# A change to a kernel

A Trainium2 kernel in raw Bass. Each change is traced through the code before it is run; then its result is given, and at the end why.

## The inputs

From the reference program:

~~~python
D_MODEL = 1024
BATCH = 1
SEQ = 128
DEPTH = 1
DEC_BATCH = 1
DEC_SEQ = 1024
PAST_LEN = 256
GRID_W = 64
D_MIX = D_MODEL
POOL_W = D_MIX // 2
POOL_WINDOWS = (2, 4, 8, 16)
N_POOL_GROUPS = 4
POOL_GROUP_DIM = POOL_W // N_POOL_GROUPS
MLSTM_W = D_MIX - POOL_W
MLSTM_HEADS = 4
MLSTM_HEAD_DIM = MLSTM_W // MLSTM_HEADS
QK_CONV_W = 3
CHUNK = 64
D_FF = 2816
N_GATE_COLS = 4 * MLSTM_HEADS
IN_COLS = POOL_W + 4 * MLSTM_W + N_GATE_COLS
ALPHA = (2.0 * DEPTH) ** 0.25
BETA = (8.0 * DEPTH) ** -0.25
LN_EPS = 1e-5
kernel_name = 'hybrid_pool_mlstm_diffusion_step'
_drawn_inputs = setup_inputs
def setup_inputs(seed: int = 0) -> dict:
    key = jax.random.key(seed)
    ks = jax.random.split(key, 26)
    f32 = jnp.float32
    def nrm(k, shape, s):
        return jax.random.normal(k, shape, f32) * s
    H, DH = MLSTM_HEADS, MLSTM_HEAD_DIM
    gate_base = jnp.array([0.0, 3.0, 0.0, 3.0], f32)[None, :, None]
    return {
        'x_prompt': nrm(ks[0], (BATCH, SEQ, D_MODEL), 1.0),
        'x_sample': nrm(ks[1], (DEC_BATCH, DEC_SEQ, D_MODEL), 1.0),
        'c': nrm(ks[2], (DEC_BATCH, D_MODEL), 1.0),
        'state_C': nrm(ks[3], (DEC_BATCH, DEPTH, 2, H, DH, DH), DH ** -0.5),
        'state_n': nrm(ks[4], (DEC_BATCH, DEPTH, 2, H, DH), 0.5),
        'state_m': nrm(ks[5], (DEC_BATCH, DEPTH, 2, H), 1.0),
        'c_ctx': nrm(ks[6], (D_MODEL,), 1.0),
        'w_ada': nrm(ks[7], (DEPTH, D_MODEL, 6 * D_MODEL), D_MODEL ** -0.5),
        'b_ada': nrm(ks[8], (DEPTH, 6 * D_MODEL), 0.02),
        'w_in': nrm(ks[9], (DEPTH, D_MODEL, IN_COLS), D_MODEL ** -0.5),
        'b_gates': (gate_base + nrm(ks[10], (DEPTH, 4, H), 0.5)).reshape(DEPTH, N_GATE_COLS),
        'w_qk_conv': nrm(ks[11], (DEPTH, QK_CONV_W, 2 * MLSTM_W), QK_CONV_W ** -0.5),
        'hn_g': 1.0 + nrm(ks[12], (DEPTH, MLSTM_W), 0.05),
        'w_pool': nrm(ks[13], (DEPTH, N_POOL_GROUPS, POOL_GROUP_DIM, POOL_GROUP_DIM), POOL_GROUP_DIM ** -0.5),
        'pool_scale': 1.0 + nrm(ks[14], (DEPTH, POOL_W), 0.05),
        'w_out': nrm(ks[15], (DEPTH, D_MIX, D_MODEL), BETA * D_MIX ** -0.5),
        'ln1_g': 1.0 + nrm(ks[16], (DEPTH, D_MODEL), 0.05),
        'ln1_b': nrm(ks[17], (DEPTH, D_MODEL), 0.02),
        'w_up': nrm(ks[18], (DEPTH, D_MODEL, 2 * D_FF), D_MODEL ** -0.5),
        'w_dw': nrm(ks[19], (DEPTH, 3, 3, D_FF), 1.0 / 3.0),
        'b_dw': nrm(ks[20], (DEPTH, D_FF), 0.02),
        'w_down': nrm(ks[21], (DEPTH, D_FF, D_MODEL), BETA * D_FF ** -0.5),
        'ln2_g': 1.0 + nrm(ks[22], (DEPTH, D_MODEL), 0.05),
        'ln2_b': nrm(ks[23], (DEPTH, D_MODEL), 0.02),
    }
def setup_inputs(seed=0):
    import zlib
    import numpy as np
    out = dict(_drawn_inputs(seed))
    spreads = {}
    factors = {'state_C': 8.0,
     'state_n': 8.0,
     'state_m': 8.0,
     'hn_g': 8.0,
     'pool_scale': 4.685,
     'ln1_b': 2.748,
     'b_dw': 8.0,
     'ln2_b': 2.913}
    for name, (base, spread) in spreads.items():
        noise = np.random.default_rng([zlib.crc32(name.encode()), seed]).standard_normal(out[name].shape)
        drawn = base * np.exp(spread * noise) if base else spread * noise
        out[name] = __import__('jax').numpy.asarray(drawn.astype(out[name].dtype))
    for name, factor in factors.items():
        out[name] = (out[name] * factor).astype(out[name].dtype)
    return out
~~~

## The kernel

This version passes the check below. Parts that the changes do not touch are left out, as marked.

~~~python
import concourse.bass as bass
from concourse import mybir
import numpy as np
from contextlib import ExitStack
F32 = mybir.dt.float32
F32R = mybir.dt.float32r
ALU = mybir.AluOpType
ACT = mybir.ActivationFunctionType
P = 128
DM = 1024
KT = DM // P
LAT, CTX = 1024, 128
T = LAT + CTX
NT = T // P
LT = NT - 1
# ... lines 16 to 18 left out
H = 4
# ... lines 20 to 28 left out
RAWN = 4
NPROJ = 16
N_ACT_TAP = 6
U_LO = 28
U_C = 2 * NPROJ
U_OUT = U_C + 2 * H
U_UP = U_OUT + NG * KT * 2
# ... lines 36 to 40 left out
V_C, V_CC, V_BADA, V_HN, V_PS, V_CONV, V_BDW, NV = 0, 8, 16, 64, 68, 72, 96, 118
# ... lines 42 to 63 left out
GATE_JOBS = {(4, 2): "gT", (6, 1): "grow", (8, 0): "mcol", (9, 2): "tok"}
# ... lines 65 to 70 left out
assert ada_done(2 * NPROJ) == N_ADA2 * KT
ADA_COLS = {min(n for n in range(3, 2 * NPROJ) if ada_done(n) >= KT * (j + 1)) + 2: j for j in range(N_ADA2)}
# ... lines 73 to 77 left out
def layer(nc, x_prompt, x_sample, c, state_C, state_n, state_m, c_ctx, w_ada, b_ada, w_in, b_gates,
          w_qk_conv, hn_g, w_pool, pool_scale, w_out, ln1_g, ln1_b, w_up, w_dw, b_dw, w_down,
          ln2_g, ln2_b, inv_count, y_prompt, y_sample, new_C, new_n, new_m, scan_rows, gate_rows, pool_out, x1_rows):
    with ExitStack() as stack, nc.allow_non_contiguous_dma(reason="normaliser column of the state, stabiliser rows"):
# ... lines 82 to 90 left out
        raw = place("raw", [P, RAWN, UC])
# ... lines 92 to 143 left out
        tok = place("tok", [P, 3, P])
# ... lines 145 to 154 left out
        kw = place("kw", [P, 2, H, P])
# ... lines 156 to 213 left out
        ps = stack.enter_context(nc.psum_tensor("ps", [P, 8, 512], F32))
        raw_in = [sem(f"raw_in{b}") for b in range(RAWN)]
# ... lines 216 to 241 left out
        pe_s, p_ready, pe_kt, kw_ready = ([sem(f"{n}{d}") for d in both] for n in ("pe_s", "p_ready", "pe_kt", "kw_ready"))
        pe_num, num_used, pe_u, u_used = ([sem(f"{n}{d}") for d in both] for n in ("pe_num", "num_used", "pe_u", "u_used"))
# ... lines 244 to 270 left out
        def x_rows(x_s, x_p, t):
            return x_s[0, t * P:(t + 1) * P, :] if t < LT else x_p[0, :, :]
        def who(t):
            return int(t >= LT)
# ... lines 275 to 282 left out
        def scan_chunks(s):
            return (s, LT - 1 - s) if s < LT else (LT, LT)
        def row0(d, ck):
            return DIR * d + ck
        def rows_of(d, ck):
            return slice(row0(d, ck), row0(d, ck) + NT * (H - 1) + 1, NT)
        NSTEP = NT
# ... lines 290 to 294 left out
        def lo_ready(n):
            pool_mix, pool_up, dve_down = U_OUT - U_LO, (U_OUT + U_UP) // 2 - U_LO, (U_UP - U_OUT) // 2 + U_LO
            if n < U_LO:
                return wlo_dve, n + 1
            if n < U_OUT:
                return wlo_pool, n - U_LO + 1
            if n < U_UP:
                return (wlo_pool, pool_mix + (n - U_OUT) // 2 + 1) if n % 2 else (wlo_dve, U_LO + (n - U_OUT) // 2 + 1)
# ... lines 303 to 313 left out
        def wait_raw_free(eng, n):
            if n >= RAWN:
                wait_lo(eng, n - RAWN)
        def h_bank(ck):
            return 5 if ck < LT else 7
        def raw_wait(eng, n):
            eng.wait_ge(raw_in[n % RAWN], 16 * (n // RAWN + 1))
        final = [(s, ck) for s in range(LT // 2, LT) for ck in scan_chunks(s)] + [(LT, LT)]
        block = stack.enter_context(nc.Block())
        @block.sync
        def _(sp):
# ... lines 325 to 336 left out
            def load_proj(n):
                wait_raw_free(sp, n)
                tile, half = proj_unit(n)
                col = proj_col(tile)
                sp.dma_start(raw[:, n % RAWN, :].rearrange("p (k n) -> p k n", k=KH),
                             proj_v[:, half * KH:(half + 1) * KH, col:col + P]
                             ).then_inc(raw_in[n % RAWN], 16)
# ... lines 344 to 347 left out
            load_proj(0)
            load_proj(1)
            for i in range(3, N_LOAD1):
                load_ada1(i)
            load_proj(2)
            load_proj(3)
# ... lines 354 to 369 left out
                sp.dma_start(pool_out[0, :, g, grp(r)], pohi[:, :].bitcast(F32)).then_inc(pohi_out, 16)
                sp.wait_ge(polo_ready, po_n + 1)
                sp.dma_start(pool_out[1, :, g, grp(r)], polo[:, :].bitcast(F32)).then_inc(polo_out, 16)
                po_n += 1
            pairs = 0
            for n in range(2 * NPROJ):
                if n + RAWN < U_OUT:
                    load_proj(n + RAWN)
                if n >= 23:
                    spill_pool()
                while pairs < N_ADA2 * KT // 2 and 2 * (pairs - 1) <= (0, 0, 2, 4, ADA_FIRST)[min(n, 4)] + ada_done(n - 1) - ADA_FIRST:
                    blk, pair = 4 + pairs // 4, pairs % 4
                    if pairs >= 2:
                        sp.wait_ge(ada_used, pairs - 1)
                    sp.dma_start(adaw[:, pairs % 2, :, :], ada_v[:, 2 * pair:2 * pair + 2, blk * AC:(blk + 1) * AC]
                                 ).then_inc(ada_in[pairs % 2], 16)
                    pairs += 1
                if n == 12:
                    sp.wait_ge(exps_ready, 1)
                    sp.dma_start(scan_rows[0], nM[:, :]).then_inc(rows_out, 16)
                    sp.dma_start(scan_rows[1], ai[:, :]).then_inc(rows_out, 16)
                    for d in both:
                        sp.dma_start(new_m[0, 0, d].rearrange("(h a) -> h a", a=1),
                                     gcol[rows_of(d, LT), 3:4]).then_inc(state_out, 16)
            def scan_load(s):
                for d in both:
                    if s >= 2:
                        sp.wait_ge(pe_num[d], 2 * (s - 1))
                    sp.dma_start(Dm[:, s % 2, d, :, :], scan_rows[0, rows_of(d, scan_chunks(s)[d]), :].partition_broadcast(P)
                                 ).then_inc(dm_in[s % 2][d], 16)
                if s < LT:
                    for d in both:
                        if s >= 1:
                            sp.wait_ge(pe_num[d], 2 * s)
                        sp.dma_start(Qa[:, d, :, :], scan_rows[1, rows_of(d, scan_chunks(s)[d]), :].partition_broadcast(P)
                                     ).then_inc(qa_in[d], 16)
            while po_n < 11:
                spill_pool()
            sp.wait_ge(rows_out, 32)
            sp.wait_ge(pe_ada, N_ADA1 + N_ADA2)
            sp.wait_ge(tok_ready, 1)
            sp.wait_ge(pool_y, 4)
            scan_load(0)
            for d in both:
                sp.dma_start(Cs[:, d, :, 0:P], state_C[0, 0, d].rearrange("h k v -> k h v")).then_inc(cs_in, 16)
                sp.dma_start(Cs[:, d, :, P:P + 1],
                             state_n[0, 0, d].rearrange("h (k a) -> k h a", a=1)).then_inc(cs_in, 16)
            while po_n < 12:
                spill_pool()
            sp.wait_ge(growT_ready, 1)
            sp.dma_start(gate_rows[0], growT[:, :]).then_inc(gate_out, 16)
            for s in range(NSTEP):
                if s + 1 < NSTEP:
                    scan_load(s + 1)
                if 2 * NPROJ + s + RAWN < U_OUT:
                    load_proj(2 * NPROJ + s + RAWN)
            def load_out(n):
                wait_raw_free(sp, n)
                j = n - U_OUT
                k, half = (j // 2) % KT, j % 2
                sp.dma_start(raw[:, n % RAWN, :], w_out[0, k * P:(k + 1) * P, half * UC:(half + 1) * UC]
                             ).then_inc(raw_in[n % RAWN], 16)
            for n in range(U_OUT, U_OUT + RAWN):
                load_out(n)
            for d in both:
                sp.wait_ge(u_used[d], 2 * NSTEP - 2)
                sp.dma_start(new_C[0, 0, d].rearrange("h k v -> k h v"), Cs[:, d, :, 0:P]).then_inc(state_out, 16)
                sp.dma_start(new_n[0, 0, d].rearrange("h (k a) -> k h a", a=1), Cs[:, d, :, P:P + 1]).then_inc(state_out, 16)
            def load_x(t):
                if t >= 4:
                    sp.wait_ge(y_out[t % 4], 16 * (t // 4))
                    sp.wait_ge(tb_ready, t - 3)
                sp.dma_start(yt[:, t % 4, :], x_rows(x_sample, x_prompt, t)).then_inc(y_in[t % 4], 16)
            def store_x1(t):
                sp.wait_ge(x1_ready, t + 1)
                sp.dma_start(x1_rows[t], yt[:, t % 4, :]).then_inc(y_out[t % 4], 16)
            for n in range(U_OUT + RAWN, U_UP):
                g, r = divmod(n - U_OUT, 2 * KT)
                if n in (U_OUT + 5, U_OUT + 6):
                    for d in both:
                        sp.wait_ge(pe_kt[d], NSTEP)
                        sp.wait_ge(pe_s[d], NSTEP)
                    row, vector = ((0, ln1_g), (1, ln1_b))[n - U_OUT - 5]
                    sp.dma_start(lnrows[:, row, :], vector[0].partition_broadcast(P)).then_inc(ln_in, 16)
                if n == U_OUT + 8:
                    for d in both:
                        sp.wait_ge(pe_u[d], 2 * NSTEP - 2)
                    sp.wait_ge(gate_out, 16)
                    load_gate_rows(sp, grows, 0, grows_in)
                if n == U_OUT + 12:
                    sp.wait_ge(mixlo_ready, NG)
                if U_OUT + 12 <= n < U_OUT + 12 + GT:
                    load_x(n - U_OUT - 12)
                if g >= 1:
                    if r == 2:
                        load_x(GT * g)
                    if r == 12:
                        store_x1(GT * g - 3)
                    if r == 14:
                        load_x(GT * g + 1)
                        store_x1(GT * g - 2)
                if g >= 2 and r == 0:
                    load_x(GT * g - 1)
                    store_x1(GT * (g - 1) - 1)
                load_out(n)
            load_x(NT - 1)
            store_x1(GT * (NG - 1) - 1)
            up_v = w_up[0].rearrange("(k p) n -> p k n", p=P)
            def load_up(i, col):
                for q in range(4):
                    if i is None:
                        wait_raw_free(sp, U_UP + q)
                    else:
                        free, count = lo_ready(U_UP + q)
                        sp.wait_ge(free, 4 * i + (count - RAWN))
# ... lines 485 to 508 left out
            for g in range(NG):
                peeled = 8 if g == 0 else 0
                for r in range(peeled):
                    load_down(r % 4, r // 2 * P, *lo_ready(U_DOWN + r - RAWN))
                for first, last in ((2, 4), (4, 6), (6, 8), (8, FT // 2)) if g == 0 else ((0, 5), (5, 6), (6, 8), (8, FT // 2)):
                    with sp.Fori(first, last) as pair:
                        for q in range(4):
                            free, count = lo_ready(U_DOWN + g * GU + 8 + q)
                            load_down(q, pair * (2 * P) + q // 2 * P, free, 4 * pair + (count - 8 - RAWN))
# ... lines 518 to 547 left out
        def _(pe):
# ... lines 549 to 657 left out
            def gate_job(kind):
# ... lines 659 to 662 left out
                elif kind == "grow":
# ... lines 664 to 667 left out
                elif kind == "mcol":
                    pe.wait_ge(mrow_ready, 1)
                    mm(ps[:, 7, 0:1], mrow[0:1, :], one11[0:1, :], start=True, stop=True).then_inc(pe_mcol, 1)
                elif kind == "tok":
# ... lines 672 to 675 left out
            def misc_job(job):
# ... lines 677 to 687 left out
                elif kind == "pool":
# ... lines 689 to 697 left out
            for n in range(4, 2 * NPROJ):
# ... lines 699 to 712 left out
            def o_unit(n, g):
                if g == 0:
                    wait_lo(pe, n)
                    if n % 2 == 0:
                        pe.wait_ge(tile_out, NPROJ - 1 if n == U_C else NPROJ + (n - U_C) // 2)
# ... lines 718 to 728 left out
            def scores(s, d):
                ck = scan_chunks(s)[d]
                if s == 0:
                    pe.wait_ge(silu_done, 2 * H)
                    pe.wait_ge(tile_out, NPROJ)
# ... lines 734 to 739 left out
            def k_transposes(s, d):
                ck = scan_chunks(s)[d]
                if d == 1:
                    pe.wait_ge(kw_ready[0], s + 1)
                elif s >= 1:
                    pe.wait_ge(kw_ready[1], s)
# ... lines 746 to 749 left out
                last.then_inc(pe_kt[d], 1)
            def numerators(s, d):
                ck = scan_chunks(s)[d]
                pe.wait_ge(p_ready[d], s + 1)
                if s < LT:
# ... lines 755 to 759 left out
                    elif s >= 1:
# ... lines 761 to 763 left out
                elif s >= 1:
                    pe.wait_ge(*((u_used[1], 2 * s) if s < LT else (num_used[1], s)))
                for pair in range(2):
                    for hh in range(2):
                        h = 2 * pair + hh
                        out = ps[:, 6 + pair, hh * (P + 1):(hh + 1) * (P + 1)]
                        last = mm(out, Dm[:, s % 2, d, h, :], v1[:, ck, h, :], start=True, stop=(s == LT))
                        if s < LT:
                            last = mm(out, Qa[:, d, h, :], Cs[:, d, h, :], start=False, stop=True)
                    last.then_inc(pe_num[d], 1)
            def updates(s, d):
                ck = scan_chunks(s)[d]
                pe.wait_ge(kw_ready[d], s + 1)
                if d == 0:
                    pe.wait_ge(num_used[1], s + 1)
                else:
                    pe.wait_ge(u_used[0], 2 * s + 2 if s < LT else 2 * s)
                for pair in range(2):
                    for hh in range(2):
                        h = 2 * pair + hh
                        last = mm(ps[:, 6 + pair, hh * (P + 1):(hh + 1) * (P + 1)], kw[:, d, h, :], v1[:, ck, h, :],
                                  start=True, stop=True)
                    last.then_inc(pe_u[d], 1)
            hT = [0]
            def h_transposes(ck):
                pe.wait_ge(hn_ready, hT[0] + 1)
                if ck < LT:
                    if hT[0]:
                        pe.wait_ge(hT_used, hT[0])
                    pe.wait_ge(kw_ready[1], final[hT[0]][0] + 2)
                else:
                    pe.wait_ge(u_used[1], 2 * NSTEP - 2)
# ... lines 796 to 799 left out
            for s in range(NSTEP):
                n = U_C + s + 1
                def slot(g):
                    if n < U_OUT:
# ... lines 804 to 807 left out
                if 1 <= s < LT:
# ... lines 809 to 818 left out
                if s != LT - 1:
# ... lines 820 to 822 left out
            updates(LT, 1)
# ... lines 824 to 834 left out
            pe.wait_ge(tile_out, NPROJ + H)
            pe.wait_ge(p_ready[1], NSTEP)
            pe.wait_ge(kw_ready[1], NSTEP)
            pe.wait_ge(hT_used, LT)
            pe.wait_ge(pool_back, 32)
            for g in range(NG):
                for k in range(KT):
                    for half in range(2):
                        n = U_OUT + (g * KT + k) * 2 + half
# ... lines 844 to 861 left out
                    if g == 0 and k == 1:
                        h_transposes(LT)
# ... lines 864 to 918 left out
            def down_mms(g, i, q_bank, kt_slot, n_slot, start, stop):
                hi_w, lo_w = dslot(n_slot)
                hi_u, lo_u = uslot(kt_slot)
                tok = slice(i * P, (i + 1) * P)
                out = ps[:, down_bank(g, 2 * i + q_bank), :]
                mm(out, hi_u[:, tok], hi_w, start=start, stop=False)
                mm(out, hi_u[:, tok], lo_w, start=False, stop=False)
                return mm(out, lo_u[:, tok], hi_w, start=False, stop=stop)
            for g in range(NG):
# ... lines 928 to 974 left out
                for i in range(GT):
                    very_last = g == NG - 1 and i == GT - 1
                    rs = range(GU - 8, GU)
                    for r in sorted(rs, key=lambda r: r % 2) if very_last else rs:
# ... lines 979 to 985 left out
                        elif i == GT - 1 and not very_last:
# ... lines 987 to 990 left out
        def _(act):
            link = chain(act, act_chain)
            fn = nc.scalar.activation
            def hi(n):
# ... lines 995 to 997 left out
                fn(whi[:, n % 2, :], raw[:, n % RAWN, :], ACT.Copy).then_inc(whi_ready, 1)
# ... lines 999 to 1009 left out
            fn(colv[:, :], ps[:, 7, 0:NV], ACT.Copy).then_inc(cols_ready, 1)
            half = NTAP * FT // 2
            def xT_evac(t):
                act.wait_ge(pe_xT, t + 1)
                fn(xT[:, :, chunk(t)], ps[:, 2 * (t % 3):2 * (t % 3) + 2, :].rearrange("p a (k n) -> p (a k) n", n=P),
                   ACT.Copy).then_inc(xT_out, 1)
            def arow_evac(j):
# ... lines 1017 to 1019 left out
                fn(arow[:, j % 2, :], ps[0:2, 6, :], ACT.Copy).then_inc(arow_ready, 1)
            def x_norm(t):
                act.wait_ge(nmr_ready, t + 1)
                fn(xt[:, t, :], xt[:, t, :], ACT.Identity, scale=rstd[:, t % 4, :], bias=nmr[:, t % 4, :]).then_inc(xn_ready, 1)
            def h1_parts(k):
# ... lines 1025 to 1027 left out
                for w, tok_ in ((0, slice(0, LAT)), (1, slice(LAT, T))):
                    last = fn(xT[:, k, tok_], xT[:, k, tok_], ACT.Identity,
                              scale=ada1p[:, 0, k, w:w + 1], bias=adaT[:, A_SH1 + k, w:w + 1])
                last.then_inc(mod_ready, 1)
                act.wait_ge(mod_ready, k + 1)
                fn(h1hi[:, k, :], xT[:, k, :], ACT.Copy).then_inc(h1hi_ready, 1)
# ... lines 1034 to 1051 left out
            fn(wg2[:, :, 0:NGATE], wgr[:, :, :], ACT.Copy).then_inc(wghi_ready, 1)
            act.wait_ge(pe_rows, 2)
            fn(dwc[:, :].rearrange("p (j n) -> p j n", j=2),
               ps[:, 7, P:3 * P].rearrange("p (j n) -> p j n", j=2)[:, :, 0:half], ACT.Copy).then_inc(cols_ready, 1)
            def po_evac(j):
# ... lines 1057 to 1061 left out
                fn(po[:, :], ps[:, 7, 0:GN], ACT.Copy, scale=colv[:, V_PS + g:V_PS + g + 1]).then_inc(po_ready, 1)
                act.wait_ge(po_ready, j + 1)
                fn(pohi[:, :], po[:, :], ACT.Copy).then_inc(pohi_ready, 1)
# ... lines 1065 to 1067 left out
            def pool_tile_out(tile):
                act.wait_ge(pe_unit, tile + 3)
                b0 = 3 * tile
                fn(qk[:, H + tile, :].rearrange("p (g n) -> p g n", g=NG), ps[:, b0:b0 + 3, 0:GN], ACT.Copy
# ... lines 1072 to 1076 left out
            def v_evac(h, part):
# ... lines 1078 to 1080 left out
                fn(v1[:, c0:c1, h, 0:P], ps[:, 7, 0:(c1 - c0) * P].rearrange("p (c n) -> p c n", n=P), ACT.Copy
                   ).then_inc(v_ready, 1)
            for n in range(4, 2 * NPROJ):
# ... lines 1084 to 1088 left out
                if n == 5:
                    act.wait_ge(f_abs, 1)
                    link(fn(Wr[:, :], lf[:, :], ACT.Exp, scale=-1.0))
                    fn(Wr[:, :], Wr[:, :], ACT.Ln, bias=1.0).then_inc(ln_ready, 1)
                hi(n + 2)
                if n % 2:
                    tile = n // 2
                    act.wait_ge(pe_unit, n + 1)
                    if tile < H:
                        dst = qk[:, H + tile, :]
                    elif tile < 2 * H:
                        dst = qk[:, tile - H, :]
                    else:
                        dst = work[:, tile % 2, :]
                        if tile >= 2 * H + 2:
                            act.wait_ge(conv_done, tile - 2 * H - 1)
                    b0 = 3 * (tile % 2)
                    j = tile - 2 * H
                    if 0 <= j < N_ACT_TAP:
                        if j < H:
                            act.wait_ge(pe_v, 3 * (j + 1))
                        else:
                            act.wait_ge(pe_pool, 3 * (j - H + 1))
                        fn(qk[:, j, :].rearrange("p (g n) -> p g n", g=NG), ps[:, b0:b0 + 3, 0:GN], ACT.Copy,
                           scale=colv[:, V_CONV + KT + j:V_CONV + KT + j + 1])
                    fn(dst.rearrange("p (g n) -> p g n", g=NG), ps[:, b0:b0 + 3, 0:GN], ACT.Copy).then_inc(tile_out, 1)
                    if 2 * H < tile < NPROJ - 1:
                        silu(tile - 2 * H - 1)
                if n == 8:
                    act.wait_ge(exps_in, 1)
                    fn(ai[:, :], nM[:, :], ACT.Exp, bias=gcol[:, 2:3])
                    fn(enm[:, :], enm[:, :], ACT.Exp)
                    fn(gcol[:, 4:5], gcol[:, 4:5], ACT.Exp)
                    fn(Wr[:, :], Ac[:, :], ACT.Exp, bias=gcol[:, 5:6]).then_inc(exps_ready, 1)
            po_evac(9)
            po_evac(10)
            silu(2 * H - 2)
            po_evac(11)
            silu(2 * H - 1)
            act.wait_ge(pe_grows, 1)
            fn(growT[:, :], ps[0:2 * KT, 6, 0:P], ACT.Copy).then_inc(growT_ready, 1)
            def d_exps(s, d):
                ck = scan_chunks(s)[d]
                act.wait_ge(dm_in[s % 2][d], 16 * (s // 2 + 1))
                if s == 0:
                    act.wait_ge(tok_ready, 1)
                for h in range(H):
                    r = row0(d, ck) + NT * h
# ... lines 1137 to 1142 stand in the diff
                act.wait_ge(h_shifted, normed[0] + 1)
                for h in range(H):
                    last = fn(hacc[:, ck, h, :], hacc[:, ck, h, :], ACT.Identity, scale=rsh[:, b, h, :], bias=nmh[:, b, h, :])
                last.then_inc(hn_ready, 1)
                normed[0] += 1
            def h_evac():
                ck = final[fin[0]][1]
                act.wait_ge(pe_hT, fin[0] + 1)
                fn(qk[:, 0:H, chunk(ck)], ps[:, h_bank(ck), :].rearrange("p (h n) -> p h n", h=H), ACT.Copy
                   ).then_inc(hT_used, 1)
                fin[0] += 1
            d_exps(0, 0)
            d_exps(0, 1)
            for s in range(NSTEP):
                n = U_C + s
                if n < U_OUT:
                    if s % 2:
                        act.wait_ge(pe_unit, n + 1)
# ... lines 1161 to 1170 stand in the diff
                    h_norm()
                for _ in done:
                    h_evac()
            h_norm()
            act.wait_ge(tile_out, NPROJ + H)
            for j in range(H):
                last = fn(work[:, j, :], work[:, j, :], ACT.Sigmoid)
            last.then_inc(sig_ready, 1)
            def mix_hi(g):
                act.wait_ge(ml_ready, g + 1)
                fn(mixhi[:, H:2 * H, grp(g)], qk[:, 0:H, grp(g)], ACT.Copy).then_inc(mixhi_ready, 1)
            def modulate2(t, bank):
                act.wait_ge(pe_yT, t + 1)
                if t >= 1:
                    act.wait_ge(h2lo_ready, t)
                w = who(t)
                for k in range(KT):
                    last = fn(hm2[:, k, :], ps[:, bank + k // 4, (k % 4) * P:(k % 4 + 1) * P], ACT.Identity,
                              scale=ada1p[:, 1, k, w:w + 1], bias=adaT[:, A_SH2 + k, w:w + 1])
                last.then_inc(hm2_act, 1)
                act.wait_ge(hm2_act, t + 1)
                fn(h2hi[:, :, chunk(t)], hm2[:, :, :], ACT.Copy).then_inc(h2hi_ready, 1)
            for g in range(NG):
                for k in range(KT):
                    for half in range(2):
                        hi(U_OUT + (g * KT + k) * 2 + half + 2)
                        r = 2 * k + half
                        if g == 0:
                            if r == 2:
                                mix_hi(0)
                            if r == 4:
                                h_evac()
                                mix_hi(1)
                            if r == 7:
                                mix_hi(2)
                    if g >= 1 and k >= 5:
                        modulate2((g - 1) * GT + k - 5, out_bank(g, 2 * GT))
            for i in range(GT):
                modulate2((NG - 1) * GT + i, out_bank(NG - 1, 2 * GT))
            def up_tile(i, first=False, last_tile=False):
                for q in range(4):
                    m = q + 2
                    act.wait_ge(raw_in[m % 4], 16 * i + 16 * (U_UP // 4 + 1 + m // 4))
                    act.wait_ge(pe_unit, 4 * i + (U_UP + q + 1))
                    fn(whi[:, m % 2, :], raw[:, m % 4, :], ACT.Copy).then_inc(whi_ready, 1)
                    if q == 1:
                        g0 = 4 if first else 0
                        if not first:
                            act.wait_ge(conv_ready, i)
                        fn(gs[:, :].rearrange("p (g n) -> p g n", g=NG), ps[:, g0:g0 + 3, 0:GN], ACT.Copy).then_inc(g_out, 1)
# ... lines 1221 to 1229 left out
            fn(growT2[:, :], ps[0:2 * KT, 7, 0:P], ACT.Copy).then_inc(growT_ready, 1)
# ... lines 1231 to 1233 left out
            def down_hi(n, m):
                act.wait_ge(raw_in[m], 16 * (n // RAWN + 1))
                act.wait_ge(pe_unit, max(U_DOWN, n - DRING + 1))
                fn(dslot(n)[0], raw[:, m, :], ACT.Copy).then_inc(whi_ready, 1)
            def us_hi(g, kt, slot):
                fn(uslot(slot)[0], u[:, kt, grp(g)], ACT.Copy).then_inc(ushi_ready, 1)
# ... lines 1240 to 1249 left out
            for g in range(NG):
# ... lines 1251 to 1255 left out
                with act.Fori(1 if g == 0 else 0, 5) as step:
                    for j in range(8):
# ... lines 1258 to 1260 left out
                        fn(dslot(n0 + r)[0], raw[:, r % 4, :], ACT.Copy).then_inc(whi_ready, 1)
                        if r % 2:
                            fn(uslot(kt0 + r // 2)[0], u[:, bass.ds(4 * step + r // 2, 1), grp(g)], ACT.Copy).then_inc(ushi_ready, 1)
        @block.gpsimd
        def _(pool):
# ... lines 1266 to 1283 left out
            for g, win in enumerate(WINDOWS):
# ... lines 1285 to 1336 left out
                link(tt(mid, res, bc(invt[:, g, 0:GRID_H].unsqueeze(2), [P, GRID_H, GRID_W]), ALU.mult))
                link(tt(res, mid, bc(invt[:, g, GRID_H:GRID_H + GRID_W].unsqueeze(1), [P, GRID_H, GRID_W]), ALU.mult))
                link(tt(bctx[:, 8:8 + CTX], ac[:, 8:8 + CTX], invt[:, g, GRID_H + GRID_W:], ALU.mult))
# ... lines 1340 to 1346 left out
            def lo(n):
                pool.wait_ge(whi_ready, n + 1)
                sub_hi(wlo[:, n % 2, :], raw[:, n % RAWN, :], whi[:, n % 2, :]).then_inc(wlo_pool, 1)
            def select(s, d):
# ... lines 1351 to 1355 left out
                if s < LT:
                    ck = scan_chunks(s)[d]
# ... lines 1358 to 1360 left out
                    tt(Qa[:, d, :, :], Qa[:, d, :, :], qk[:, 0:H, chunk(ck)], ALU.mult).then_inc(qa_ready[d], 1)
            for n in range(23, 2 * NPROJ):
# ... lines 1363 to 1371 left out
            for s in range(NSTEP):
                n = U_C + s + 2
                if n < U_OUT or n == U_OUT + 1:
                    lo(n)
                if s == LT - 1:
                    pool.wait_ge(pohi_out, 16 * 12)
                    pool.wait_ge(polo_out, 16 * 12)
                    pool.wait_ge(pe_unit, U_OUT)
# ... lines 1380 to 1388 left out
                if s + 1 < NSTEP:
# ... lines 1390 to 1404 left out
            def gain_mult(buf, t, rows, count):
                pool.wait_ge(lnorm, count)
                tt(buf[:, t % 4, :], buf[:, t % 4, :], rows[:, 0, :], ALU.mult).then_inc(g_mult, 1)
# ... lines 1408 to 1410 left out
            for g in range(NG):
# ... lines 1412 to 1414 left out
                for r in range(2 * KT):
                    n = U_OUT + g * 2 * KT + r + 2
# ... lines 1417 to 1470 left out
        def _(dve):
# ... lines 1472 to 1487 left out
            def normalise(out, buf, slot, ready, count):
                dve.wait_ge(ready, count)
                return tsc(out, buf, mv[:, slot, 0:1], rstd[:, slot, :], ALU.subtract, ALU.mult)
            def neg_mean(t):
# ... lines 1492 to 1494 left out
                stt(nmr[:, t % 4, :], mv[:, t % 4, 0:1], -1.0, rstd[:, t % 4, :], ALU.mult, ALU.mult).then_inc(nmr_ready, 1)
# ... lines 1496 to 1512 left out
            def lo(n):
                dve.wait_ge(whi_ready, n + 1)
                tt(wlo[:, n % 2, :], raw[:, n % RAWN, :], whi[:, n % 2, :].bitcast(F32), ALU.subtract).then_inc(wlo_dve, 1)
# ... lines 1516 to 1518 left out
            def ada1_acc(i):
                if i % KH == 0:
                    dve.wait_ge(ada1_in[4 + i // KH], 16)
                for w, v0 in enumerate((V_C, V_CC)):
                    src, s_col, out = adaw1[:, 4 + i // KH, i % KH, :], colv[:, v0 + i:v0 + i + 1], aacc[:, w, :]
                    if i == 0:
                        last = tsc(out, src, s_col, None, ALU.mult)
                    else:
                        last = stt(out, src, s_col, out, ALU.mult, ALU.add)
# ... lines 1528 to 1571 left out
            def gate_chain1():
# ... lines 1573 to 1575 left out
                stt(lf[:, :], fr[:, :], -1.0, fr[:, :], ALU.mult, ALU.max).then_inc(f_abs, 1)
            def gate_chain2():
# ... lines 1578 to 1580 left out
                v.tensor_tensor_scan(Bc[fw, :], onesr[fw, :], lf[fw, :], 0.0, ALU.mult, ALU.add)
                link(v.tensor_tensor_scan(Bc[bw, ::-1], onesr[bw, :], lf[bw, ::-1], 0.0, ALU.mult, ALU.add))
# ... lines 1583 to 1590 left out
            def gate_chain3():
# ... lines 1592 to 1595 left out
                for d in both:
                    first = 0 if d == 0 else LT - 1
                    link(v.tensor_copy(mrow[:, rows_of(d, first)], m0row[:, d * H:(d + 1) * H]))
                for d in both:
                    for h in range(H):
                        r = row0(d, 0) + NT * h
                        if d == 0:
                            src, dst = slice(r, r + LT - 1), slice(r + 1, r + LT)
                        else:
                            src, dst = slice(r + LT - 1, r, -1), (slice(r + LT - 2, r - 1, -1) if r else slice(LT - 2, None, -1))
# ... lines 1606 to 1608 left out
            def gate_chain4():
                dve.wait_ge(pe_mcol, 1)
                link(v.tensor_copy(gcol[:, 2:3], ps[:, 7, 0:1]))
                tsc(nM[:, :], CM[:, :], gcol[:, 2:3], -1.0, ALU.max, ALU.mult)
# ... lines 1613 to 1617 left out
            def gate_chain5():
                dve.wait_ge(pe_tok, 1)
                v.tensor_copy(tok[:, 0, :], ps[:, 7, 0:P])
                tsc(tok[:, 1, :], ps[:, 7, P:2 * P], QK_SCALE, None, ALU.mult)
                v.tensor_copy(tok[:, 2, :], ps[:, 7, 2 * P:3 * P])
# ... lines 1623 to 1625 left out
            def conv(j):
# ... lines 1627 to 1634 left out
                if j >= N_ACT_TAP:
                    link(tsc(dst, src, w[1], None, ALU.mult))
                for a in (0, 2):
                    for t0, t1 in ((0, LAT), (LAT, T)):
                        o, i_ = (slice(t0 + 1, t1), slice(t0, t1 - 1)) if a == 0 else (slice(t0, t1 - 1), slice(t0 + 1, t1))
                        last = stt(dst[:, o], src[:, i_], w[a], dst[:, o], ALU.mult, ALU.add)
# ... lines 1641 to 1643 left out
            def ada_unit(u):
# ... lines 1645 to 1650 left out
                for w, v0 in enumerate((V_C, V_CC)):
                    src, s_col, out = adaw[:, pair % 2, u % 2, :], colv[:, v0 + kk:v0 + kk + 1], aacc[:, w, :]
                    if kk == 0:
                        last = tsc(out, src, s_col, None, ALU.mult)
                    else:
                        last = stt(out, src, s_col, out, ALU.mult, ALU.add)
                if u % 2:
                    last.then_inc(ada_used, 1)
                    dve.wait_ge(ada_used, pair + 1)
                else:
                    link(last)
            h1_lo(5)
            ada_unit(0)
            h1_lo(6)
            ada_unit(1)
            h1_lo(7)
            ada_unit(2)
            ada_unit(3)
            lo(4)
            graw_evac(0)
            lo(5)
            ada_unit(4)
            graw_evac(1)
            ada_unit(5)
            graw_evac(2)
            gate_inputs()
            ada_unit(6)
            ada_unit(7)
            for n in range(4, 2 * NPROJ):
                if n == 5:
                    gate_chain1()
                if n == 7:
                    gate_chain3()
                if n == 10:
                    gate_chain5()
                if n == 5:
                    gate_chain2()
                if n + 2 < U_LO:
                    lo(n + 2)
                if n == 8:
                    gate_chain4()
                for unit in range(ada_done(n - 1), ada_done(n)):
                    ada_unit(unit)
                if n % 2 == 0 and n // 2 > 2 * H:
                    conv(n // 2 - 1 - 2 * H)
            dve.wait_ge(pe_ada, N_ADA1 + N_ADA2)
            link(ada_evac(6, A_G1, A_G2))
            tsc(ada1p[:, 1, :, :], adaT[:, A_SC2:A_SC2 + KT, :], 1.0, None, ALU.add).then_inc(ada_b, 1)
            conv(2 * H - 1)
            dve.wait_ge(tok_ready, 1)
            def head_cols(table, d, ck, shape):
                return bc(table[:, rows_of(d, ck)].unsqueeze(2), shape)
            def p_make(s, d):
                dve.wait_ge(pe_s[d], s + 1)
# ... lines 1705 to 1717 stand in the diff
                dve.wait_ge(pe_num[d], 2 * s + 2)
                acc4 = ps[:, 6:8, 0:2 * (P + 1)].rearrange("p a (h n) -> p a h n", h=2)
                rd = rden[:, :, :].rearrange("p (a h) n -> p a h n", a=2)
                den, num = acc4[:, :, :, P:P + 1], acc4[:, :, :, 0:P]
                em = tok[:, 2, rows_of(d, ck)].rearrange("p (a h n) -> p a h n", a=2, n=1)
                link(stt(rd, den, -1.0, em, ALU.mult, ALU.max))
                link(tt(rd, rd, den, ALU.max))
                link(v.reciprocal(rden[:, :, :], rden[:, :, :]))
                rb = bc(rd, [P, 2, 2, P])
                if ck not in seen:
                    seen.add(ck)
                    out = hacc[:, ck, :, :].rearrange("p (a h) n -> p a h n", a=2)
                    tt(out, num, rb, ALU.mult).then_inc(num_used[d], 1)
                    dve.wait_ge(num_used[d], s + 1)
                else:
                    tmp = tmph[:, :, :].rearrange("p (a h) n -> p a h n", a=2)
                    tt(tmp, num, rb, ALU.mult).then_inc(num_used[d], 1)
                    dve.wait_ge(num_used[d], s + 1)
                    link(tt(hacc[:, ck, :, :], hacc[:, ck, :, :], tmph[:, :, :], ALU.add))
            def u_add(s, d):
                ck = scan_chunks(s)[d]
                for pair in range(2):
                    dve.wait_ge(pe_u[d], (2 * s if s < LT else 2 * s - 2) + pair + 1)
                    for hh in range(2):
                        h = 2 * pair + hh
                        add = ps[:, 6 + pair, hh * (P + 1):(hh + 1) * (P + 1)]
                        r = row0(d, ck) + NT * h
                        if s < LT:
                            last = stt(Cs[:, d, h, :], Cs[:, d, h, :], decb[:, r:r + 1], add, ALU.mult, ALU.add)
                        else:
                            last = v.tensor_copy(Cs[:, d, h, :], add)
                    last.then_inc(u_used[d], 1)
            fin = [0, 0]
            def h_stats():
                ck = final[fin[0]][1]
                b = fin[0] % 2
                for h in range(H):
                    last = v.bn_stats(sth[:, b, h, :], hacc[:, ck, h, :])
                link(last)
                for h in range(H):
                    last = v.bn_aggr(mvh[:, b, h, :], sth[:, b, h, :])
                link(last)
                tsc(mvh[:, b, :, 1:2], mvh[:, b, :, 1:2], EPS, None, ALU.add).then_inc(hvar_ready, 1)
                fin[0] += 1
            def h_shift():
                b = fin[1] % 2
                dve.wait_ge(hrstd_ready, fin[1] + 1)
                if fin[1] >= 2:
                    dve.wait_ge(hn_ready, fin[1] - 1)
                stt(nmh[:, b, :, :], mvh[:, b, :, 0:1], -1.0, rsh[:, b, :, :], ALU.mult, ALU.mult).then_inc(h_shifted, 1)
                fin[1] += 1
            dve.wait_ge(cs_in, 64)
            for s in range(NSTEP):
                if s == LT:
# ... lines 1772 to 1781 stand in the diff
                num_evac(s, 1)
                if s < LT - 1 or s == LT:
                    u_add(s, 0)
                for _ in [ck for at, ck in final if at == s]:
                    h_stats()
            u_add(LT, 1)
            h_shift()
            def ml(g):
                dve.wait_ge(sig_ready, 1)
                dve.wait_ge(hT_used, LT if g < NG - 1 else NT)
                for h in range(H):
                    last = stt(qk[:, h, grp(g)], qk[:, h, grp(g)], colv[:, V_HN + h:V_HN + h + 1], work[:, h, grp(g)],
                               ALU.mult, ALU.mult)
                last.then_inc(ml_ready, 1)
            nst = [0]
            def residual(t, buf, tmp, rows, out_sem, out_count, used, before):
                g, i = t // GT, t % GT
                dve.wait_ge(y_in[t % 4], 16 * (t // 4 + 1 + before * times(t % 4)))
                for half in range(2):
                    dve.wait_ge(out_sem, out_count(g, i, half))
                    cols = slice(half * 512, (half + 1) * 512)
                    tt(tmp[:, cols], ps[:, (down_bank if before else out_bank)(g, 2 * i + half), :], rows[:, who(t), cols], ALU.mult).then_inc(used, 1)
                dve.wait_ge(used, 2 * (t + 1))
                link(stt(buf[:, t % 4, :], buf[:, t % 4, :], ALPHA, tmp[:, :], ALU.mult, ALU.add))
            def ln_stats(buf):
                slot = nst[0] % 4
                for b in range(2):
                    ins = v.bn_stats(stats[:, slot, 6 * b:6 * b + 6], buf[:, b * 512:(b + 1) * 512])
                link(ins)
                link(v.bn_aggr(mv[:, slot, :], stats[:, slot, :]))
                tsc(mv[:, slot, 1:2], mv[:, slot, 1:2], EPS, None, ALU.add).then_inc(var_ready, 1)
                nst[0] += 1
            def ln_norm(out, buf, j):
                return normalise(out, buf, j % 4, rstd_ready, NT + j + 1)
            dve.wait_ge(ada_b, 1)
            def res1(t):
                if t >= 1:
                    dve.wait_ge(pe_yT, t // GT * GT)
                residual(t, yt, tb, grows, pe_unit, lambda g, i, half: U_OUT + (g + 1) * KT * 2, out_used, 0)
            def norm1(t):
                ln_norm(yt[:, t % 4, :], yt[:, t % 4, :], 2 * GT * (t // GT) + t % GT).then_inc(lnorm, 1)
            def stats2(t):
                dve.wait_ge(x1_ready, t + 1)
                ln_stats(yt[:, t % 4, :])
            def norm2(t):
                if t >= 1:
                    dve.wait_ge(pe_yT, t)
                ln_norm(tb[:, :], yt[:, t % 4, :], 2 * GT * (t // GT) + GT + t % GT).then_inc(tb_ready, 1)
# ... lines 1830 to 1832 left out
            def gain_both(buf, t, rows, count, done):
                dve.wait_ge(lnorm, count)
                link(tt(buf[:, t % 4, :], buf[:, t % 4, :], rows[:, 0, :], ALU.mult))
                tt(buf[:, t % 4, :], buf[:, t % 4, :], rows[:, 1, :], ALU.add).then_inc(done, 1)
            for g in range(NG):
# ... lines 1838 to 1846 left out
                for r in range(2 * KT):
                    n = U_OUT + g * 2 * KT + r + 2
# ... lines 1849 to 1899 left out
            def up_tile(i, blk=None):
# ... lines 1901 to 1903 left out
                if blk is not None:
# ... lines 1905 to 1909 left out
                    for w in both:
                        out = aacc2[:, blk, w, :]
                        last = stt(out, adaw2[:, :], cpair[:, w:w + 1], out, ALU.mult, ALU.add)
# ... lines 1913 to 1916 left out
                step(tsc(acc[:, :], gs[:, :], taps[:, 4:5], None, ALU.mult), 2)
                for m, (dy, dx) in enumerate(others):
                    tap = 3 * (dy + 1) + dx + 1
                    (ro, ri), (co, ci) = shifted(GRID_H, dy), shifted(GRID_W, dx)
                    step(stt(lat3[1][:, ro, co], lat3[0][:, ri, ci], taps[:, tap:tap + 1], lat3[1][:, ro, co],
                             ALU.mult, ALU.add), 3 + m)
                for dx in (-1, 1):
                    co, ci = shifted(CTX, dx)
                    ins = stt(acc[:, LAT:T][:, co], gs[:, LAT:T][:, ci], taps[:, 4 + dx:5 + dx], acc[:, LAT:T][:, co],
                              ALU.mult, ALU.add)
# ... lines 1927 to 1932 left out
                tt(u[:, bass.ds(i, 1), :].rearrange("p a (g n) -> p (a g) n", g=NG),
                   acc[:, :].rearrange("p (g n) -> p g n", g=NG), ps[:, 3:6, 0:GN], ALU.mult).then_inc(u_ready, 1)
# ... lines 1935 to 1947 left out
            def res2(t, halves=1):
                bank, wide = down_bank(t // GT, 2 * (t % GT)), DM // halves
                dve.wait_ge(y_in[t % 4], 16 * (t // 4 + 1 + times(t % 4)))
                for half in range(halves):
# ... lines 1952 to 1954 left out
                    elif g < NG - 1:
# ... lines 1956 to 1960 left out
                    tt(zb[:, cols], src, grows2[:, who(t), cols], ALU.mult).then_inc(down_used, 1)
                    dve.wait_ge(down_used, t + 1 + half)
                    link(stt(zt[:, t % 4, cols], zt[:, t % 4, cols], ALPHA, zb[:, cols], ALU.mult, ALU.add))
# ... lines 1964 to 1969 left out
            def gain3(t, halves=1):
                slot, wide = (2 * NT + t) % 4, DM // halves
                dve.wait_ge(rstd_ready, 3 * NT + t + 1)
                for half in range(halves):
                    z = zt[:, t % 4, half * wide:(half + 1) * wide]
                    cols = slice(half * wide, (half + 1) * wide)
                    link(stt(z, z, mv[:, slot, 0:1], lnrows2[:, 0, cols], ALU.subtract, ALU.mult))
                    stt(z, z, rstd[:, slot, :], lnrows2[:, 1, cols], ALU.mult, ALU.add).then_inc(z_ready, 1)
# ... lines 1978 to 2060 left out
~~~

## The check

Each version is built for the chip and then run in the instruction-level simulator with its race detector on. The run must end, and the outputs must be finite and agree with the reference within bounds. A version can fail by a data race, a semaphore race, a deadlock, NaN or inf, wrong values, a read of memory that it has not written, or a refusal by the build. The simulator fills memory that was never written with NaN and refuses most reads of bytes that still belong to an earlier tile.

## Change 1, to the kernel above

~~~diff
--- before.py
+++ after.py
@@ -1137,6 +1137,15 @@
                     D = Dm[:, s % 2, d, h, :]
                     last = fn(D, D, ACT.Exp, bias=tok[:, 0, r:r + 1])
                 last.then_inc(d_exp[d], 1)
+            def kw_make(s, d):
+                ck = scan_chunks(s)[d]
+                act.wait_ge(pe_kt[d], s + 1)
+                if s >= 1:
+                    act.wait_ge(pe_u[d], 2 * s if s < LT else 2 * s - 2)
+                for h in range(H):
+                    r = row0(d, ck) + NT * h
+                    last = fn(kw[:, d, h, :], ps[:, 5, h * P:(h + 1) * P], ACT.Copy, scale=tok[:, 1, r:r + 1])
+                last.then_inc(kw_ready[d], 1)
             fin, normed = [0], [0]
             def h_norm():
                 ck, b = final[normed[0]][1], normed[0] % 2
@@ -1161,10 +1170,12 @@
                         fn(work[:, s // 2, :].rearrange("p (g n) -> p g n", g=NG), ps[:, 0:3, 0:GN], ACT.Copy).then_inc(tile_out, 1)
                     hi(n + 2)
                 done = [ck for at, ck in final if at == s - 1]
+                kw_make(s, 0)
                 if s + 1 < NSTEP:
                     d_exps(s + 1, 0)
                 for _ in done[:1]:
                     h_norm()
+                kw_make(s, 1)
                 if s + 1 < NSTEP:
                     d_exps(s + 1, 1)
                 for _ in done[1:]:
@@ -1705,13 +1716,6 @@
                 dve.wait_ge(d_sel[d], s + 1)
                 D = Dm[:, s % 2, d, :, :].rearrange("p h n -> p (h n)")
                 stt(D, ps[:, 3 + d, :], QK_SCALE, D, ALU.mult, ALU.mult).then_inc(p_ready[d], 1)
-            def kw_make(s, d):
-                ck = scan_chunks(s)[d]
-                dve.wait_ge(pe_kt[d], s + 1)
-                if s >= 1:
-                    dve.wait_ge(pe_u[d], 2 * s if s < LT else 2 * s - 2)
-                tt(kw[:, d, :, :], ps[:, 5, :].rearrange("p (h n) -> p h n", h=H),
-                   head_cols(tok[:, 1, :], d, ck, [P, H, P]), ALU.mult).then_inc(kw_ready[d], 1)
             seen = set()
             def num_evac(s, d):
                 ck = scan_chunks(s)[d]
@@ -1772,10 +1776,8 @@
                     lo(U_OUT)
                 p_make(s, 0)
                 p_make(s, 1)
-                kw_make(s, 0)
                 if 1 <= s < LT:
                     u_add(s - 1, 1)
-                kw_make(s, 1)
                 num_evac(s, 0)
                 for _ in [ck for at, ck in final if at == s - 1]:
                     h_shift()
~~~

### Trace

1. Hunks in order.
 - ACT gains `kw_make`: reads bank 5 of `ps` and `tok[:, 1, r]`, writes `kw[:, d, h, :]`, waits `pe_kt[d]` and `pe_u[d]`, increments `kw_ready[d]`.
 - The ACT loop calls `kw_make(s, 0)` before `d_exps(s + 1, 0)`, and `kw_make(s, 1)` after the first `h_norm`.
 - DVE loses its definition.
 - DVE loses both calls, around `u_add(s - 1, 1)`.

2. Values. `row0(d, ck) + NT*h` is ck+9h plus the direction offset. `rows_of(d, ck)` runs from row0 to row0+27 in steps of 9, the same four columns. Head h reads `ps[:, 5, 128h:128h+128]`, and four heads fill exactly 512 floats. The product is the one the removed `tt` formed.

3. Legality. The Trainium skill (ScalarE) allows PSUM operands and a per-partition scale. `po_evac` already uses `ACT.Copy` with a column scale. The output is SBUF `kw`, with the shape and type it had. Its page puts cheap functions such as copy in every table set, so no load is implied beside Exp.

4. Is `tok[:, 1, :]` visible to ACT? DVE writes it in `gate_chain5` between `tok[:, 0, :]` and `tok[:, 2, :]`. `d_exps(0, 0)` waits `tok_ready` 1 before reading `tok[:, 0, :]`, which is written even earlier. The new reads follow that wait on ACT. The exact increment is in left-out lines, but DVE itself waits `tok_ready` 1 before using the table, and the skill calls VectorE strict FIFO. Ordered.

5. Is `kw` overwritten while PE reads it? For s=1 the wait is `pe_u[d]` 2, both pairs of `updates(0, d)`. For s=4 it is 8. For s=8 it is 14: updates for s=0..6, since s=7 is skipped under `s != LT - 1` for d=0. The last increment covers four FIFO ACT instructions, the form `d_exps` uses. PE waits `kw_ready[d]` s+1. This holds.

6. Bank 5. `k_transposes(s, 1)` waits `kw_ready[0]` s+1, and `k_transposes(s, 0)` waits `kw_ready[1]` s. Those increments now come from the ACT read itself. `h_transposes` waits `kw_ready[1]` at final+2: for the s=4 results that is 6, `kw_make(5, 1)`. After the scan PE waits `kw_ready[1]` NSTEP=9. No other engine touches the bank unsynchronised in the printed lines.

7. Can ACT block itself at s=5? `kw_make(5, 0)` needs `pe_kt[0]` 6 and `pe_u[0]` 10. The latter is `updates(4, 0)`, needing `num_used[1]` 5 from DVE step 4. `d_exps(6, 0)` needs Dm slot 0, loaded after `pe_num` 10, numerators of step 4. SP first passes the Qa load for s=5, which needs the same 10. None needs `kw_ready[1]` 6.

8. The first `h_norm` at s=5 now stands before `kw_make(5, 1)`. It waits `h_shifted`, which DVE issues after `num_evac(5, 0)`. That needs `numerators(5, 0)`: `p_ready[0]` 6 and perhaps `u_used[1]` 10. `updates(4, 1)` needs `kw_ready[1]` 5, made in ACT step 4, and `u_used[0]` 10 from DVE step 4. So the chain avoids `kw_make(5, 1)`, unless PE waits `kw_ready[1]` 6 before `numerators(5, 0)`; the PE loop order is left out. The printed waits show no such need for the numerators.

9. The second `h_shift` also precedes `num_evac(5, 1)`. It waits `hrstd_ready`, not incremented in ACT's printed `h_norm`; its producer is left out. `hn_ready` fi-1 is at least one result behind, so it does not need the second `h_norm`.

10. Ends. At s=0 neither `pe_u` wait is issued, and both transposes follow scores: `kw_make(0, 0)` releases `k_transposes(0, 1)`, then d_exps(1, 0) needs no numerator, then `kw_make(0, 1)`. At s=8 no `d_exps` remains; `numerators(8, 0)` waits `num_used[1]` 8 and `h_norm` proceeds, then `kw_make(8, 1)` serves `updates(LT, 1)`.

11. Waits DVE loses: `pe_kt` and `pe_u`. `u_add` has its own `pe_u` waits before writing `Cs`, and `num_evac` its own `pe_num`. `p_make` has `pe_s` and `d_sel`. Overlap of `kw` with earlier buffers is left out; ACT's `kw_make(0, 0)` follows all silus, the scores and the Dm load, itself behind `pool_y` 4.

12. No fault is established. The riskiest new access is `kw_make(s, 1)` behind `h_norm`, where `numerators(s, 0)` depends only on `kw_ready[1]` s. For the bank itself, `pe.wait_ge(kw_ready[0], s + 1)` closes the reuse. A pass is forecast, with residual deadlock risk in the hidden PE order.

Verdict before the run: it passes the check (chance of passing: 83 in 100).

### Result

The version deadlocked.

~~~text
DeadlockException: Deadlock detected!
simulate(): machine quiescent with 23 timeline(s) still parked — deadlock:
  core 0 I-3612: parked on SemWait { wait: SyncWait { sync_type: semaphore, id: 196, ant_name: Some("kw_ready0"), wait_mode: sem_ge_imm, wait_value: Some(7), wait_reg: None }, receive_overhead_ns: 29 }
  core 0 I-423: parked on SemWait { wait: SyncWait { sync_type: semaphore, id: 198, ant_name: Some("pe_num0"), wait_mode: sem_ge_imm, wait_value: Some(14), wait_reg: None }, receive_overhead_ns: 0 }
  core 0 I-6467: parked on SemWait { wait: SyncWait { sync_type: semaphore, id: 100, ant_name: Some("raw_in0"), wait_mode: sem_ge_imm, wait_value: Some(176), wait_reg: None }, receive_overhead_ns: 4 }
  core 0 I-7609: parked on SemWait { wait: SyncWait { sync_type: semaphore, id: 184, ant_name: Some("d_exp0"), wait_mode: sem_ge_imm, wait_value: Some(8), wait_reg: None }, receive_overhead_ns: 35 }
[cut]
~~~

## Trying a fix

The printed part of the message closes a ring at s = 6. With `U_OUT` = 40, `raw_in0` 176 is the ScalarE wait of `hi(40)`, which stands before the new `kw_make(6, 0)`. Unit 40 is loaded by `load_out`, after all scan loads on the sync queue. That queue is parked on `pe_num0` 14, `numerators(6, 0)`. TensorE wants `kw_ready0` 7, likely in `k_transposes(6, 1)` ahead of those numerators, and `kw_make(6, 0)` alone supplies it. `d_exp0` 8, from `d_exps(7, 0)`, waits behind the same `hi`. The remaining timelines are cut. The added call `kw_make(s, 0)` after `hi(n + 2)` sets it off; on VectorE it bypassed that wait. Both step-6 `kw_make` calls must precede `hi(40)`. `hi(41)` needs only step-6 numerators and can stay, since Pool's `lo(41)` waits for it.

~~~diff
--- before.py
+++ after.py
@@ -1169,5 +1169,6 @@
                         act.wait_ge(pe_unit, n + 1)
                         fn(work[:, s // 2, :].rearrange("p (g n) -> p g n", g=NG), ps[:, 0:3, 0:GN], ACT.Copy).then_inc(tile_out, 1)
-                    hi(n + 2)
+                    if n + 2 != U_OUT:
+                        hi(n + 2)
                 done = [ck for at, ck in final if at == s - 1]
                 kw_make(s, 0)
@@ -1177,4 +1178,6 @@
                     h_norm()
                 kw_make(s, 1)
+                if n + 2 == U_OUT:
+                    hi(n + 2)
                 if s + 1 < NSTEP:
                     d_exps(s + 1, 1)
~~~

Both `kw_make` calls of step 6 now run before the wait for unit 40, so the numerators, the scan loads and `load_out(40)` can follow. `whi_ready` keeps its order and count, and the first printed user of that unit is VectorE's `lo(U_OUT)` at s = 8. The added risk is that `hi(40)` also stands behind the first `h_norm`, whose producer chain is partly hidden. A later ring or a bank 5 or `kw` race could still appear. A pass is likelier than not. Chance of passing: 79 in 100.

The patched version passed the check.

The run confirms that the ring at `s = 6` is gone; the patched version was not run on a chip. The patch cures the fault. At `s = 6`, `hi(40)` no longer runs ahead of the first `h_norm` and both `kw_make` calls. "Both" was not proven needed: the waits for `kw_ready[1]` 7 are those of `k_transposes(7, 0)`, of `updates(6, 1)` and of `h_transposes` for the `s = 5` results, and no printed line puts one of them ahead of the step-6 numerators. `hi(41)` also needs `wait_raw_free`, not "only" numerators. The place of `k_transposes(6, 1)` was a guess at left-out lines. The wait of `hi` on `raw_in` stands in left-out lines too; the count 176 fits unit 40.

## Why change 1 failed

The rule comes from the code: a wait must not stand, on an in-order queue, in front of work whose result is needed to meet that wait.

Before the change `kw_make` ran on DVE, so ACT could stall at `hi(40)` while PE and SP went on.

A chip would hang too, since the waits can never be met; the Trainium skill (Debugging Trainium Hangs) names an unsatisfiable set of semaphore waits as a usual cause.

The trace in hindsight. Step 7 asked whether ACT can block itself, but tested only `s = 5`. It followed `kw_make`, `d_exps` and the `Dm` and `Qa` loads. The context line `hi(n + 2)`, two lines above the new call, was visited by no step. It was assumed that ACT always reaches `kw_make`.

Running `s = 6` gives `hi(40)`. `U_OUT = U_C + 2 * H` and the SP loop `for n in range(U_OUT, U_OUT + RAWN)`, placed after the scan loop, show that its load is issued only after the last `scan_load`.

Step 8 put its doubt on PE waiting for `kw_ready[1]` 6 before `numerators(5, 0)`, and step 12 repeated a doubt about the PE order. Step 12 was also wrong that `numerators(s, 0)` depends only on `kw_ready[1]` s: in the message a wait for `kw_ready0` 7 is parked while `pe_num0` 14 is still missing, so `numerators(6, 0)` needed `kw_make(6, 0)` as well. The fault lay in what stood ahead of the new call on ACT, and the patched version passed with the PE code untouched. The value arithmetic in steps 2 and 5 holds.

To carry over. When work moves to another in-order engine, list every wait already ahead of it on that queue, and run the trips where an index crosses a stage boundary such as `U_OUT`, following each wait back through the DMA issue order.
